# Feed-forward hidden dimension cut into five slices, with a smaller shared activation tile ring

A Trainium2 kernel in Tile, reviewed for correctness before it was run.

## The reference

~~~python
import jax, jax.numpy as jnp
from jax import lax
import numpy as np
D_MODEL = 2048
BATCH = 1
SEQ = 256
DEPTH = 1
EPS = 1e-6
A_HEADS = 16
A_KV_HEADS = 4
A_HEAD_DIM = 64
A_WIDTH = A_HEADS * A_HEAD_DIM
A_KV_WIDTH = A_KV_HEADS * A_HEAD_DIM
WINDOW = 128
BLOCK = 128
ROT_DIM = A_HEAD_DIM // 4
ROPE_THETA = 500000.0
B_HEADS = 8
B_KEY_DIM = 128
B_VAL_DIM = 128
B_KEY_WIDTH = B_HEADS * B_KEY_DIM
B_WIDTH = B_HEADS * B_VAL_DIM
CHUNK = 64
FF_DIM = 5632
PLE_DIM = 256
SPLITS = (A_WIDTH, A_KV_WIDTH, A_KV_WIDTH, B_KEY_WIDTH, B_KEY_WIDTH, B_WIDTH, B_WIDTH, D_MODEL, D_MODEL)
IN_DIM = A_WIDTH + 2 * A_KV_WIDTH + 2 * B_KEY_WIDTH + 2 * B_WIDTH + 2 * D_MODEL
kernel_name = "hybrid_swa_sink_hgrn2_macaron_ple"
def rmsnorm(x, w):
    x32 = x.astype(jnp.float32)
    y = x32 * lax.rsqrt(jnp.mean(x32 * x32, axis=-1, keepdims=True) + EPS)
    return (y * w.astype(jnp.float32)).astype(x.dtype)
def swiglu(h, w_gate, w_up, w_down):
    return (jax.nn.silu(h @ w_gate) * (h @ w_up)) @ w_down
def partial_rope(t, positions):
    t32 = t.astype(jnp.float32)
    rot, rest = t32[..., :ROT_DIM], t32[..., ROT_DIM:]
    inv_freq = jnp.power(jnp.float32(ROPE_THETA), -jnp.arange(0, ROT_DIM, 2, dtype=jnp.float32) / ROT_DIM)
    ang = positions.astype(jnp.float32)[..., None] * inv_freq
    cos, sin = jnp.cos(ang)[:, :, None, :], jnp.sin(ang)[:, :, None, :]
    x1, x2 = rot[..., :ROT_DIM // 2], rot[..., ROT_DIM // 2:]
    out = jnp.concatenate([x1 * cos - x2 * sin, x2 * cos + x1 * sin, rest], axis=-1)
    return out.astype(t.dtype)
def sliding_window_attention(q, k, v, sinks):
    b, s = q.shape[0], q.shape[1]
    nb = s // BLOCK
    g = A_HEADS // A_KV_HEADS
    qb = q.reshape(b, nb, BLOCK, A_KV_HEADS, g, A_HEAD_DIM)
    kb = k.reshape(b, nb, BLOCK, A_KV_HEADS, A_HEAD_DIM)
    vb = v.reshape(b, nb, BLOCK, A_KV_HEADS, A_HEAD_DIM)
    def with_prev(t):
        prev = jnp.pad(t[:, :-1], ((0, 0), (1, 0), (0, 0), (0, 0), (0, 0)))
        return jnp.concatenate([prev, t], axis=2)
    kk, vv = with_prev(kb), with_prev(vb)
    scale = A_HEAD_DIM ** -0.5
    scores = jnp.einsum('bnqhgd,bnkhd->bnhgqk', qb, kk).astype(jnp.float32) * scale
    qi = jnp.arange(BLOCK)[:, None]
    kj = jnp.arange(2 * BLOCK)[None, :]
    dist = qi + BLOCK - kj
    blk = jnp.arange(nb)[:, None, None]
    allowed = (dist >= 0) & (dist < WINDOW) & ((blk > 0) | (kj >= BLOCK))
    scores = jnp.where(allowed[None, :, None, None], scores, -jnp.inf)
    sink = sinks.astype(jnp.float32).reshape(A_KV_HEADS, g)[None, None, :, :, None, None]
    m = jnp.maximum(jnp.max(scores, axis=-1, keepdims=True), sink)
    e = jnp.exp(scores - m)
    denom = jnp.sum(e, axis=-1, keepdims=True) + jnp.exp(sink - m)
    probs = (e / denom).astype(v.dtype)
    o = jnp.einsum('bnhgqk,bnkhd->bnqhgd', probs, vv)
    return o.reshape(b, s, A_WIDTH)
def hgrn2_chunk_step(state, inp):
    q, k, v, log_f = inp
    cum = jnp.cumsum(log_f, axis=2)
    causal = jnp.tril(jnp.ones((CHUNK, CHUNK), dtype=bool))
    diff = cum[:, :, :, None, :] - cum[:, :, None, :, :]
    decay = jnp.exp(jnp.where(causal[None, None, :, :, None], diff, -jnp.inf))
    scores = jnp.einsum('bhtd,bhsd,bhtsd->bhts', q, k, decay)
    o = scores @ v + jnp.einsum('bhtd,bhde->bhte', q * jnp.exp(cum), state)
    last = cum[:, :, -1:, :]
    new_state = jnp.exp(last[:, :, 0, :])[..., None] * state + jnp.einsum('bhsd,bhse->bhde', k * jnp.exp(last - cum), v)
    return new_state, o
def hgrn2(q_pre, f_pre, i_in, lb):
    b, s = q_pre.shape[0], q_pre.shape[1]
    nc = s // CHUNK
    f32 = f_pre.astype(jnp.float32)
    q = jax.nn.silu(q_pre.astype(jnp.float32))
    log_f = jnp.logaddexp(jnp.log(lb), jnp.log1p(-lb) + jax.nn.log_sigmoid(f32))
    k = (1.0 - lb) * jax.nn.sigmoid(-f32)
    v = i_in.astype(jnp.float32)
    def to_chunks(t):
        return t.reshape(b, nc, CHUNK, B_HEADS, t.shape[-1]).transpose(1, 0, 3, 2, 4)
    state0 = jnp.zeros((b, B_HEADS, B_KEY_DIM, B_VAL_DIM), jnp.float32)
    _, o = lax.scan(hgrn2_chunk_step, state0, (to_chunks(q), to_chunks(k), to_chunks(v), to_chunks(log_f)))
    return o.transpose(1, 0, 3, 2, 4).reshape(b, s, B_HEADS, B_VAL_DIM)
def setup_inputs(seed: int = 0) -> dict:
    key = jax.random.key(seed)
    ks = jax.random.split(key, 24)
    def nrm(k, shape, fan_in):
        return jax.random.normal(k, shape, jnp.float32) * fan_in ** -0.5
    def gain(k, shape):
        return 1.0 + 0.02 * jax.random.normal(k, shape, jnp.float32)
    return {
        "x": jax.random.normal(ks[0], (BATCH, SEQ, D_MODEL), jnp.float32),
        "p": jax.random.normal(ks[1], (DEPTH, BATCH, SEQ, PLE_DIM), jnp.float32),
        "positions": jnp.broadcast_to(jnp.arange(SEQ, dtype=jnp.int32), (BATCH, SEQ)),
        "ffn1_norm": gain(ks[2], (DEPTH, D_MODEL)),
        "ffn1_w_gate": nrm(ks[3], (DEPTH, D_MODEL, FF_DIM), D_MODEL),
        "ffn1_w_up": nrm(ks[4], (DEPTH, D_MODEL, FF_DIM), D_MODEL),
        "ffn1_w_down": nrm(ks[5], (DEPTH, FF_DIM, D_MODEL), FF_DIM),
        "mix_norm": gain(ks[6], (DEPTH, D_MODEL)),
        "w_in": nrm(ks[7], (DEPTH, D_MODEL, IN_DIM), D_MODEL),
        "attn_sinks": 0.5 * jax.random.normal(ks[8], (DEPTH, A_HEADS), jnp.float32),
        "hgrn_lower_bound": 0.1 * jax.random.normal(ks[9], (DEPTH + 1, B_KEY_WIDTH), jnp.float32),
        "hgrn_norm": gain(ks[10], (DEPTH, B_WIDTH)),
        "w_up_a": nrm(ks[11], (DEPTH, A_WIDTH, D_MODEL), A_WIDTH),
        "w_up_b": nrm(ks[12], (DEPTH, B_WIDTH, D_MODEL), B_WIDTH),
        "w_out": nrm(ks[13], (DEPTH, D_MODEL, D_MODEL), D_MODEL),
        "ffn2_norm": gain(ks[14], (DEPTH, D_MODEL)),
        "ffn2_w_gate": nrm(ks[15], (DEPTH, D_MODEL, FF_DIM), D_MODEL),
        "ffn2_w_up": nrm(ks[16], (DEPTH, D_MODEL, FF_DIM), D_MODEL),
        "ffn2_w_down": nrm(ks[17], (DEPTH, FF_DIM, D_MODEL), FF_DIM),
        "ple_norm": gain(ks[18], (DEPTH, D_MODEL)),
        "ple_w_gate": nrm(ks[19], (DEPTH, D_MODEL, D_MODEL), D_MODEL),
        "ple_w_proj": nrm(ks[20], (DEPTH, PLE_DIM, D_MODEL), PLE_DIM),
        "final_norm": gain(ks[21], (D_MODEL,)),
    }
def reference(x, p, positions, ffn1_norm, ffn1_w_gate, ffn1_w_up, ffn1_w_down, mix_norm, w_in,
              attn_sinks, hgrn_lower_bound, hgrn_norm, w_up_a, w_up_b, w_out, ffn2_norm,
              ffn2_w_gate, ffn2_w_up, ffn2_w_down, ple_norm, ple_w_gate, ple_w_proj, final_norm):
    b, s = x.shape[0], x.shape[1]
    offsets = np.cumsum(SPLITS)[:-1].tolist()
    lb_all = jnp.cumsum(jax.nn.softmax(hgrn_lower_bound.astype(jnp.float32), axis=0), axis=0)
    for l in range(DEPTH):
        h = rmsnorm(x, ffn1_norm[l])
        x = x + 0.5 * swiglu(h, ffn1_w_gate[l], ffn1_w_up[l], ffn1_w_down[l])
        h = rmsnorm(x, mix_norm[l])
        proj = h @ w_in[l]
        q_a, k_a, v_a, q_b, f_b, i_b, og_b, gate_a, gate_b = jnp.split(proj, offsets, axis=-1)
        q_a = partial_rope(q_a.reshape(b, s, A_HEADS, A_HEAD_DIM), positions)
        k_a = partial_rope(k_a.reshape(b, s, A_KV_HEADS, A_HEAD_DIM), positions)
        v_a = v_a.reshape(b, s, A_KV_HEADS, A_HEAD_DIM)
        out_a = sliding_window_attention(q_a, k_a, v_a, attn_sinks[l])
        lb = lb_all[l].reshape(B_HEADS, B_KEY_DIM)
        o_b = hgrn2(q_b.reshape(b, s, B_HEADS, B_KEY_DIM), f_b.reshape(b, s, B_HEADS, B_KEY_DIM),
                    i_b.reshape(b, s, B_HEADS, B_VAL_DIM), lb)
        o_b = rmsnorm(o_b, hgrn_norm[l].reshape(B_HEADS, B_VAL_DIM)).astype(x.dtype)
        out_b = (o_b * jax.nn.silu(og_b.reshape(b, s, B_HEADS, B_VAL_DIM))).reshape(b, s, B_WIDTH)
        merged = jax.nn.sigmoid(gate_a) * (out_a @ w_up_a[l]) + jax.nn.sigmoid(gate_b) * (out_b @ w_up_b[l])
        x = x + merged @ w_out[l]
        h = rmsnorm(x, ffn2_norm[l])
        x = x + 0.5 * swiglu(h, ffn2_w_gate[l], ffn2_w_up[l], ffn2_w_down[l])
        g = jax.nn.sigmoid(rmsnorm(x, ple_norm[l]) @ ple_w_gate[l])
        x = x + g * (p[l].astype(x.dtype) @ ple_w_proj[l])
    return rmsnorm(x, final_norm)
_drawn_inputs = setup_inputs
def setup_inputs(seed=0):
    import zlib
    import numpy as np
    out = dict(_drawn_inputs(seed))
    spreads = {}
    factors = {'ffn1_norm': 6.663,
     'mix_norm': 6.206,
     'attn_sinks': 200.0,
     'hgrn_lower_bound': 8.0,
     'hgrn_norm': 24.31,
     'ffn2_norm': 25.191,
     'ple_norm': 200.0,
     'final_norm': 21.088,
     'p': 3.05,
     'ple_w_gate': 13.026,
     'ple_w_proj': 3.04}
    for name, (base, spread) in spreads.items():
        noise = np.random.default_rng([zlib.crc32(name.encode()), seed]).standard_normal(out[name].shape)
        drawn = base * np.exp(spread * noise) if base else spread * noise
        out[name] = __import__('jax').numpy.asarray(drawn.astype(out[name].dtype))
    for name, factor in factors.items():
        out[name] = (out[name] * factor).astype(out[name].dtype)
    return out
~~~

## The kernel before

This version passed the check below.

~~~python
import math
from contextlib import ExitStack
import numpy as np
import concourse.bass as bass
import concourse.tile as tile
from concourse import mybir
from concourse._compat import with_exitstack
F32 = mybir.dt.float32
F32R = mybir.dt.float32r
I32 = mybir.dt.int32
U8 = mybir.dt.uint8
AF = mybir.ActivationFunctionType
ALU = mybir.AluOpType
AX = mybir.AxisListType
P = 128
D = 2048
S = 256
KC = D // P
FF = 5632
EPS = 1e-6
LEVELS = (1, 2, 4, 8, 16, 32, 64)
AHEAD = 4
ACTS = 17
PRIO = 3000
class Weights:
    def __init__(self, tc, pool, order, aps):
        self.tc, self.nc, self.pool = tc, tc.nc, pool
        self.order, self.aps = order, aps
        self.done = 0
        self.used = 0
        self.ready = {}
        self.delayed = []
        self.queues = [[], []]
    def later(self, n, fn):
        self.delayed.append([n, fn])
    def pump(self):
        for d in self.delayed:
            d[0] -= 1
        due = [d for d in self.delayed if d[0] <= 0]
        self.delayed = [d for d in self.delayed if d[0] > 0]
        for _, fn in due:
            fn()
        for q, width in zip(self.queues, (1, 2)):
            for task in q[:width]:
                try:
                    next(task)
                except StopIteration:
                    q.remove(task)
    def drain(self):
        while self.delayed or any(self.queues):
            self.pump()
    def prep(self, parts=1):
        nc = self.nc
        i = self.done
        prio = PRIO if i > 12 else 0
        self.done += 1
        name, idx = self.order[i]
        src = self.aps[name]
        for j in idx:
            src = src[j]
        with self.tc.high_priority(offset=prio):
            raw = self.pool.tile([P, 1024], F32, tag="raw", name=f"raw{i}", bufs=6)
            hi = self.pool.tile([P, 1024], F32R, tag="whi", name=f"whi{i}", bufs=5)
            lo = self.pool.tile([P, 1024], F32R, tag="wlo", name=f"wlo{i}", bufs=5)
            n = 1024 // parts
            for p in range(parts):
                c = slice(p * n, (p + 1) * n)
                nc.sync.dma_start(raw[:, c], src[:, c])
                nc.scalar.copy(hi[:, c], raw[:, c])
                nc.vector.tensor_tensor(lo[:, c], raw[:, c], hi[:, c].bitcast(F32), op=ALU.subtract)
        self.ready[i] = (hi, lo)
    def next(self, key):
        i = self.used
        assert self.order[i] == key, (self.order[i], key)
        self.used += 1
        while self.done < min(i + 1 + AHEAD, len(self.order)):
            self.prep()
        self.pump()
        return self.ready.pop(i)
FF_SLICES = [(0, 6), (6, 11)]
MIX = (
    ("i", 0), ("fq", 0), ("fq", 1), ("og", 0), ("kv", 0), ("fq", 2),
    ("q", 0), ("fq", 3), ("q", 1), ("i", 1), ("og", 1),
)
GATES = ((0, 1), (), (2,), (3,))
def weight_order():
    order = []
    def add(name, *idx):
        order.append((name, tuple(idx)))
    def block(name, nb, kg1=8, kg0=0):
        for kg in range(kg0, kg1):
            add(name, kg, nb)
    def ffn(n):
        for a, b in FF_SLICES:
            for c in range(a, b):
                block(f"ffn{n}_gate", c)
                block(f"ffn{n}_up", c)
            for nb in range(4):
                block(f"ffn{n}_down", nb, 2 * b, 2 * a)
    ffn(1)
    for what, j in MIX:
        if what == "fq":
            for h in (2 * j, 2 * j + 1):
                for w in ("w_f", "w_q"):
                    for hh in range(2):
                        add(w, h, hh)
        else:
            block({"i": "w_i", "kv": "w_kv", "q": "w_qa", "og": "w_og"}[what], j)
    for nb in range(4):
        for g in GATES[nb]:
            block("w_ga", g)
            block("w_gb", g)
        block("w_ua", nb, 4)
        block("w_ub", nb, 4)
    for nb in range(4):
        block("w_out", nb)
    ffn(2)
    for nb in range(4):
        block("ple_proj", nb, 1)
        block("ple_gate", nb)
    return order
@with_exitstack
def decoder_layer(ctx: ExitStack, tc: tile.TileContext, io, out):
    nc = tc.nc
    const = ctx.enter_context(tc.tile_pool(name="const", bufs=1))
    sb = ctx.enter_context(tc.tile_pool(name="sb", bufs=1))
    psum = ctx.enter_context(tc.tile_pool(name="psum", bufs=1, space=bass.MemoryType.PSUM))
    def acc(name):
        return psum.tile([P, 512], F32, tag="acc", name=name, bufs=4)
    def misc(shape, name):
        return psum.tile(shape, F32, tag="misc", name=name, bufs=4)
    counter = [0]
    def uid(s):
        counter[0] += 1
        return f"{s}_{counter[0]}"
    def atile(shape=(P, 2, 2, S), dt=F32R, name="act"):
        return sb.tile(list(shape), dt, tag="act", name=uid(name), bufs=ACTS)
    def etile(shape=(P, 512), name="e"):
        return sb.tile(list(shape), F32, tag="e", name=uid(name), bufs=4)
    def gtile(shape=(P, 2, S), name="g"):
        return sb.tile(list(shape), F32, tag="g", name=uid(name), bufs=3)
    ident = const.tile([P, P], F32, name="ident")
    vecs = const.tile([P, 72], F32, name="vecs")
    ones = const.tile([P, P], F32, name="ones")
    nhalf = const.tile([P, 4], F32, name="nhalf")
    nc.gpsimd.memset(nhalf, -0.5)
    nc.gpsimd.memset(ones, 1.0)
    warm = const.tile([P, 4], F32, name="warm")
    nc.scalar.activation(warm, nhalf, AF.Silu)
    nc.scalar.dma_start(vecs, io["vecs"])
    gains = {n: vecs[:, i * KC:(i + 1) * KC] for i, n in enumerate(("ffn1", "mix", "ffn2", "ple"))}
    hgain = vecs[:, 64:72]
    x = [[sb.tile([P, 512], F32, tag=f"x{t}{nb}", name=f"x{t}{nb}") for nb in range(4)] for t in range(2)]
    W = Weights(tc, sb, weight_order(), io)
    def new_hT(stage):
        return [sb.tile([P, 4, 2, S], F32R, tag=f"hT{g}", name=f"hT{stage}{g}") for g in range(4)]
    def split_scaled(dst, src, g, vector=False):
        if vector:
            nc.vector.tensor_scalar(dst[:, 0], src, g, None, op0=ALU.mult)
        else:
            nc.scalar.activation(dst[:, 0], src, AF.Copy, scale=g)
        nc.vector.scalar_tensor_tensor(dst[:, 1], src, g, dst[:, 0].bitcast(F32), op0=ALU.mult, op1=ALU.subtract)
    def square_sum(ss, src):
        junk = etile([P, 512], name="junk")
        nc.scalar.activation(junk[:, 0:src.shape[1]], src, AF.Square, accum_out=ss)
    def inv_rms(ss, stage):
        r = const.tile([P, ss.shape[1]], F32, name=f"rstd{stage}")
        nc.vector.tensor_reduce(r, ss, axis=AX.X, op=ALU.add)
        nc.vector.tensor_scalar(r, r, 1.0 / D, EPS, op0=ALU.mult, op1=ALU.add)
        nc.gpsimd.tensor_tensor(r, r, nhalf[:, 0:ss.shape[1]], op=ALU.pow)
        return r
    def broadcast_cols(r, stage):
        dg = gtile([P, 2, P], name="dg")
        ps = misc([P, S], uid("rb"))
        for t in range(2):
            nc.vector.tensor_scalar(dg[:, t], ident, r[:, t:t + 1], None, op0=ALU.mult)
            nc.tensor.matmul(ps[:, t * P:(t + 1) * P], ones, dg[:, t], start=True, stop=True)
        rB = sb.tile([P, S], F32, tag="rB", name=f"rB{stage}", bufs=1)
        nc.scalar.copy(rB, ps)
        return rB
    def block_a(name, nb, stat, kgs=8, kg0=0, bank=acc):
        ps = [bank(uid("pa")) for _ in range(2)]
        for j in range(kgs):
            parts = [v.rearrange("p (c n) -> p c n", c=2) for v in W.next((name, (kg0 + j, nb)))]
            mm_a(ps, parts, stat, j, (0, 1), j == kgs - 1)
        return ps
    def mm_a(ps, parts, stat, j, ts, last, cols=slice(0, 512)):
        hi, lo = (v[:, :, cols] for v in parts)
        for c in range(2):
            ks = stat(2 * j + c)
            for t in ts:
                tok = slice(t * P, (t + 1) * P)
                nc.tensor.matmul(ps[t], ks[:, 0, tok], hi[:, c], start=(j == 0 and c == 0), stop=False)
                nc.tensor.matmul(ps[t], ks[:, 1, tok], hi[:, c], start=False, stop=False)
        for c in range(2):
            ks = stat(2 * j + c)
            for t in ts:
                tok = slice(t * P, (t + 1) * P)
                nc.tensor.matmul(ps[t], ks[:, 0, tok], lo[:, c], start=False, stop=(last and c == 1))
    def chunk_b(name, f, mov, halves=2):
        ps = acc(uid("pb"))
        for j in range(halves):
            hi, lo = W.next((name, (f, j)))
            hi, lo = (v.rearrange("p (c n) -> p c n", c=8) for v in (hi, lo))
            for c0 in (0, 4):
                k = 8 * j + c0
                mm_b(ps, hi[:, c0:c0 + 4], lo[:, c0:c0 + 4], lambda c: mov(k + c), k == 0, k + 4 == 8 * halves)
        return ps
    def mm_b(ps, hi, lo, mov, first, last):
        for c in range(4 - last):
            nc.tensor.matmul(ps, hi[:, c], mov(c), start=(first and c == 0), stop=False)
        for c in range(4):
            nc.tensor.matmul(ps[:, 0:S], lo[:, c], mov(c)[:, 0], start=False, stop=False)
        if last:
            nc.tensor.matmul(ps, hi[:, 3], mov(3), start=False, stop=True)
    def evac_b(dst, ps, rB=None):
        nc.scalar.copy(dst, ps[:, S:2 * S])
        nc.vector.tensor_tensor(dst, ps[:, 0:S], dst, op=ALU.add)
        if rB is not None:
            nc.vector.tensor_tensor(dst, dst, rB, op=ALU.mult)
    def split(dst, src):
        nc.scalar.copy(dst[:, 0], src)
        nc.vector.tensor_tensor(dst[:, 1], src, dst[:, 0].bitcast(F32), op=ALU.subtract)
    def transpose_split(dst, srcs, kp):
        pt = misc([P, 2, S], uid("tp"))
        for c in range(2):
            for t in range(2):
                i = 2 * kp + c
                nc.tensor.transpose(pt[:, c, t * P:(t + 1) * P], srcs[t][:, i * P:(i + 1) * P], ident)
        nc.scalar.copy(dst[:, :, 0], pt)
        nc.vector.tensor_tensor(dst[:, :, 1], pt, dst[:, :, 0].bitcast(F32), op=ALU.subtract)
    def ffn(n, hT, r_of, on_block):
        stat = lambda k: hT[k // 4][:, k % 4]
        for a, b in FF_SLICES:
            acts = {}
            for c in range(a, b):
                pg = block_a(f"ffn{n}_gate", c, stat)
                e = [etile(name="ff") for _ in range(2)]
                early = n == 1 and c == 0
                if early:
                    for t in range(2):
                        nc.scalar.copy(e[t], pg[t])
                        pg[t] = e[t]
                else:
                    r = r_of()
                    for t in range(2):
                        nc.scalar.activation(e[t], pg[t], AF.Silu, scale=r[:, t:t + 1])
                pu = block_a(f"ffn{n}_up", c, stat)
                if early:
                    r = r_of()
                    for t in range(2):
                        nc.scalar.activation(e[t], pg[t], AF.Silu, scale=r[:, t:t + 1])
                for t in range(2):
                    nc.vector.scalar_tensor_tensor(e[t], pu[t], r[:, t:t + 1], e[t], op0=ALU.mult, op1=ALU.mult)
                for kp in range(2):
                    acts[2 * c + kp] = at = atile()
                    W.later(3 + kp, lambda at=at, e=e, kp=kp: transpose_split(at, e, kp))
            for nb in range(4):
                ps = block_a(f"ffn{n}_down", nb, lambda k: acts[2 * a + k // 2][:, k % 2], 2 * (b - a), 2 * a)
                for t in range(2):
                    nc.vector.scalar_tensor_tensor(x[t][nb], ps[t], 0.5, x[t][nb], op0=ALU.mult, op1=ALU.add)
                if b == FF_SLICES[-1][1]:
                    on_block(nb)
    def next_stage(stage, gain):
        ss = const.tile([P, 2, 4], F32, name=f"ss{stage}")
        hT = new_hT(stage)
        r = []
        def chunks(nb, kp):
            pt = misc([P, 2, S], uid("tx"))
            for c in range(2):
                for t in range(2):
                    i = 2 * kp + c
                    nc.tensor.transpose(pt[:, c, t * P:(t + 1) * P], x[t][nb][:, i * P:(i + 1) * P], ident)
            for c in range(2):
                f = 4 * nb + 2 * kp + c
                split_scaled(hT[nb][:, 2 * kp + c], pt[:, c], gain[:, f:f + 1])
        def on_block(nb):
            for kp in range(2):
                W.later(2 + kp, lambda kp=kp: chunks(nb, kp))
            for t in range(2):
                square_sum(ss[:, t, nb:nb + 1], x[t][nb])
            if nb == 3:
                r.append(inv_rms(ss, stage))
        return hT, on_block, r
    hT = new_hT("f1")
    ss = const.tile([P, 2, 4], F32, name="ssf1")
    def load_xt(i):
        xt = gtile(name="xt")
        nc.sync.dma_start(xt, io["xT"][:, 2 * i:2 * i + 2, :])
        for c in range(2):
            k = 2 * i + c
            split_scaled(hT[k // 4][:, k % 4], xt[:, c], gains["ffn1"][:, k:k + 1], vector=(c == 1 and i < 3))
    def load_in_order(dst, src):
        tc.keep_in_program_order(nc.sync.dma_start(dst, src))
    load_xt(0)
    W.prep(parts=2)
    load_xt(1)
    for i in range(2, 5):
        W.prep()
        load_xt(i)
    for i in range(5, 8):
        W.later(i - 4, lambda i=i: load_xt(i))
    def load_x(t, nb):
        load_in_order(x[t][nb], io["x"][t, nb])
        square_sum(ss[:, t, nb:nb + 1], x[t][nb])
    load_in_order(ident, io["ident"])
    for nb in range(4):
        for t in range(2):
            W.later(5 + 2 * nb + t, lambda t=t, nb=nb: load_x(t, nb))
    first = []
    def r_first():
        if not first:
            first.append(inv_rms(ss, "f1"))
        return first[0]
    lmask = const.tile([P, 8, 64], U8, name="lmask")
    pmask = const.tile([P, P], U8, name="pmask")
    cpT = const.tile([P, 2, P], F32, name="cpT")
    sink = const.tile([P, 16], F32, name="sink")
    neg = const.tile([P, 1], F32, name="neg")
    hlb = const.tile([P, 8, 2], F32, name="hlb")
    pos = const.tile([P, 2], I32, name="pos")
    freq = const.tile([P, 8], F32, name="freq")
    lb = const.tile([P, 8], F32, name="lb")
    omlb = const.tile([P, 8], F32, name="omlb")
    cs = const.tile([P, 2, 2, 16], F32, name="cs")
    def mix_constants():
        for t_, n_ in ((cpT, "cpT"), (sink, "sink"), (hlb, "hlb"), (pos, "pos"), (freq, "freq")):
            load_in_order(t_, io[n_])
        nc.gpsimd.memset(neg, -3.0e38)
        wide = atile([P, 512], I32, name="wide")
        load_in_order(wide, io["masks"][:, 0:512])
        nc.vector.tensor_copy(lmask.rearrange("p a s -> p (a s)"), wide)
        wide = atile([P, P], I32, name="wide")
        load_in_order(wide, io["masks"][:, 512:640])
        nc.vector.tensor_copy(pmask, wide)
        lmx = const.tile([P, 8], F32, name="lmx")
        nc.vector.tensor_tensor(lmx, hlb[:, :, 0], hlb[:, :, 1], op=ALU.max)
        nc.vector.tensor_tensor(hlb, hlb, lmx.unsqueeze(2).to_broadcast([P, 8, 2]), op=ALU.subtract)
        nc.scalar.activation(hlb, hlb, AF.Exp)
        nc.vector.tensor_tensor(lmx, hlb[:, :, 0], hlb[:, :, 1], op=ALU.add)
        nc.vector.reciprocal(lmx, lmx)
        nc.vector.tensor_tensor(lb, hlb[:, :, 0], lmx, op=ALU.mult)
        nc.vector.tensor_scalar(omlb, lb, -1.0, 1.0, op0=ALU.mult, op1=ALU.add)
        ang = const.tile([P, 2, 8], F32, name="ang")
        rnd = const.tile([P, 2, 8], F32, name="rnd")
        big = const.tile([P, 2, 8], F32, name="big")
        part = const.tile([P, 2, 8], F32, name="part")
        posf = const.tile([P, 2], F32, name="posf")
        nc.vector.tensor_copy(posf, pos)
        for t in range(2):
            nc.vector.tensor_scalar(ang[:, t], freq, posf[:, t:t + 1], None, op0=ALU.mult)
        two_pi = 2.0 * math.pi
        pieces = []
        rest = two_pi
        for _ in range(5):
            m, e = math.frexp(rest)
            p_ = math.ldexp(math.floor(m * 128) / 128, e)
            pieces.append(p_)
            rest -= p_
        pieces.append(float(np.float32(rest)))
        magic = 12582912.0
        def turns(dst, src, mul):
            nc.vector.tensor_scalar(dst, src, 1.0 / (two_pi * mul), magic, op0=ALU.mult, op1=ALU.add)
            nc.vector.tensor_scalar(dst, dst, -magic, None, op0=ALU.add)
        def less(a, src, n, mul, i):
            nc.vector.scalar_tensor_tensor(a, n, -pieces[i] * mul, src, op0=ALU.mult, op1=ALU.add)
        turns(big, ang, 4096.0)
        for i in range(4):
            less(part, part if i else ang, big, 4096.0, i)
        turns(rnd, part, 1.0)
        for of_big, i in ((1, 0), (1, 1), (1, 2), (0, 0), (0, 1), (1, 3), (0, 2), (1, 4), (0, 3), (1, 5), (0, 4), (0, 5)):
            less(ang, ang, big if of_big else rnd, 4096.0 if of_big else 1.0, i)
        turns(rnd, ang, 1.0)
        for i in range(6):
            less(ang, ang, rnd, 1.0, i)
        pi_lim = 3.1415925
        nc.vector.tensor_scalar(ang, ang, pi_lim, -pi_lim, op0=ALU.min, op1=ALU.max)
        nc.vector.scalar_tensor_tensor(rnd, ang, -1.0, ang, op0=ALU.mult, op1=ALU.max)
        nc.vector.tensor_scalar(rnd, rnd, -1.0, math.pi / 2, op0=ALU.mult, op1=ALU.add)
        for t in range(2):
            nc.scalar.activation(cs[:, t, 0, 0:8], rnd[:, t], AF.Sin)
            nc.scalar.activation(cs[:, t, 1, 0:8], ang[:, t], AF.Sin)
            nc.vector.tensor_copy(cs[:, t, :, 8:16], cs[:, t, :, 0:8])
    W.later(60, mix_constants)
    mhT, on_block, mrs = next_stage("mx", gains["mix"])
    ffn(1, hT, r_first, on_block)
    hT = mhT
    mr = mrs[0]
    rB = []
    W.later(4, lambda: rB.append(broadcast_cols(mr, "mx")))
    mov_h = lambda k: hT[k // 4][:, k % 4]
    def nat(ps, func=AF.Copy):
        d = atile([P, 2, 512], F32, name="nat")
        for t in range(2):
            nc.scalar.activation(d[:, t], ps[t], func, scale=mr[:, t:t + 1])
        return d
    vb, og = {}, {}
    out_b = [None] * 4
    out_a = [None] * 4
    def rope(q, t, heads):
        v = q.rearrange("p (h d) -> p h d", d=64)[:, 0:heads, 0:16]
        tmp = gtile([P, 2, 8, 16], name="rope")
        for i in range(2):
            nc.vector.tensor_tensor(tmp[:, i, 0:heads], v, cs[:, t, i].unsqueeze(1).to_broadcast([P, heads, 16]), op=ALU.mult)
        nc.vector.tensor_tensor(v[:, :, 0:8], tmp[:, 0, 0:heads, 0:8], tmp[:, 1, 0:heads, 8:16], op=ALU.subtract)
        nc.vector.tensor_tensor(v[:, :, 8:16], tmp[:, 0, 0:heads, 8:16], tmp[:, 1, 0:heads, 0:8], op=ALU.add)
    kvn = []
    kT = []
    def kv_block(ps):
        kds = []
        both = nat(ps)
        for t in range(2):
            n = both[:, t]
            kvn.append(n)
            rope(n, t, 4)
            kd = etile([P, 4, 2, 64], name="kd")
            nc.vector.tensor_copy(kd, n[:, 0:256].rearrange("p (h d) -> p h d", d=64).unsqueeze(2).to_broadcast([P, 4, 2, 64]))
            kds.append(kd)
        yield
        yield
        k2 = atile(dt=F32, name="kT")
        kT.extend(k2[:, i] for i in range(2))
        for t in range(2):
            pt = misc([P, 4, P], uid("kt"))
            for g in range(4):
                nc.tensor.transpose(pt[:, g], kds[t][:, g].rearrange("p a d -> p (a d)"), ident)
            for i in range(2):
                nc.scalar.copy(kT[i][:, :, t * P:(t + 1) * P], pt[:, 2 * i:2 * i + 2])
            yield
    def q_block(ps, j):
        both = nat(ps)
        ns = [both[:, t] for t in range(2)]
        for t in range(2):
            rope(ns[t], t, 8)
        yield
        yield
        q2 = atile(dt=F32, name="qT")
        qT = [q2[:, i] for i in range(2)]
        for t in range(2):
            pt = misc([P, 4, P], uid("qt"))
            for i in range(4):
                nc.tensor.transpose(pt[:, i], ns[t][:, i * P:(i + 1) * P], ident)
            for i in range(2):
                nc.scalar.copy(qT[i][:, :, t * P:(t + 1) * P], pt[:, 2 * i:2 * i + 2])
            yield
        for i in range(2):
            for t in range(2):
                W.queues[1].append(attend(qT[i], 2 * j + i, t))
    def attend(qT, g, t):
        if t == 0:
            out_a[g] = atile(name="oa")
        s = etile([P, 4, P], name="s")
        tok = slice(t * P, (t + 1) * P)
        n = P * (t + 1)
        banks = [misc([P, 2, S], uid("sc")) for _ in range(2)]
        for j in range(2):
            for par in range(2):
                part = slice(par * 64, par * 64 + 64)
                nc.tensor.matmul(banks[par][:, j, 0:n], qT[part, j, tok], kT[g // 2][part, g % 2, 0:n], start=True, stop=True)
        for par in range(2):
            sp = s[:, par::2]
            ps = banks[par]
            nc.scalar.copy(sp, ps[:, :, t * P:t * P + P])
            other = ps[:, :, 0:P] if t else neg.unsqueeze(1).to_broadcast([P, 2, P])
            nc.vector.copy_predicated(sp, pmask.unsqueeze(1).to_broadcast([P, 2, P]), other)
        st = sb.tile([P, 4, 4], F32, tag="stat", name=uid("st"), bufs=4)
        snk = sink[:, 4 * g:4 * g + 4]
        mx, sm, es = st[:, 0], st[:, 1], st[:, 2]
        nc.vector.tensor_reduce(mx, s, axis=AX.X, op=ALU.max)
        nc.vector.scalar_tensor_tensor(mx, mx, 0.125, snk, op0=ALU.mult, op1=ALU.max)
        nc.vector.tensor_tensor(es, snk, mx, op=ALU.subtract)
        nc.vector.tensor_scalar(mx, mx, -1.0, None, op0=ALU.mult)
        for hh in range(4):
            nc.scalar.activation(s[:, hh], s[:, hh], AF.Exp, scale=0.125, bias=mx[:, hh:hh + 1], accum_out=sm[:, hh:hh + 1])
        nc.scalar.activation(es, es, AF.Exp)
        nc.vector.tensor_tensor(sm, sm, es, op=ALU.add)
        nc.vector.reciprocal(sm, sm)
        nc.vector.tensor_tensor(s, s, sm.unsqueeze(2).to_broadcast([P, 4, P]), op=ALU.mult)
        yield
        yield
        yield
        pt = misc([P, 4, P], uid("pt"))
        for hh in range(4):
            nc.tensor.transpose(pt[:, hh], s[:, hh], ident)
        cur = gtile([P, 4, P], name="cur")
        if t == 0:
            nc.scalar.copy(cur, pt)
        else:
            prev = gtile([P, 4, P], name="prev")
            nc.vector.tensor_tensor(cur, pt, cpT[:, 0].unsqueeze(1).to_broadcast([P, 4, P]), op=ALU.mult)
            nc.vector.tensor_tensor(prev, pt, cpT[:, 1].unsqueeze(1).to_broadcast([P, 4, P]), op=ALU.mult)
        yield
        yield
        po = misc([P, 2, P], uid("po"))
        col = slice(256 + g * 64, 256 + g * 64 + 64)
        for par in range(2):
            dst = po[par * 64:par * 64 + 64]
            nc.tensor.matmul(dst, kvn[t][:, col], cur[:, par::2], start=True, stop=(t == 0))
            if t == 1:
                nc.tensor.matmul(dst, kvn[0][:, col], prev[:, par::2], start=False, stop=True)
        for pr in range(2):
            o = out_a[g][:, pr]
            nc.scalar.copy(o[:, 0, tok], po[:, pr])
            nc.vector.tensor_tensor(o[:, 1, tok], po[:, pr], o[:, 0, tok].bitcast(F32), op=ALU.subtract)
    sTs = {}
    def hgrn_scores(z, j):
        zf, zq = z[:, 0], z[:, 1]
        zs = atile(dt=F32, name="zs")
        zp = zs[:, 0]
        sg = etile([P, 2, S], name="sg")
        nc.scalar.activation(zp, zf, AF.Sigmoid)
        nc.scalar.activation(zf, zf, AF.Sigmoid, scale=-1.0)
        nc.scalar.activation(sg, zq, AF.Sigmoid)
        nc.vector.tensor_tensor(zq, zq, sg, op=ALU.mult)
        for i in range(2):
            h = slice(2 * j + i, 2 * j + i + 1)
            nc.vector.tensor_scalar(zp[:, i], zp[:, i], omlb[:, h], lb[:, h], op0=ALU.mult, op1=ALU.add)
            nc.vector.tensor_scalar(zf[:, i], zf[:, i], omlb[:, h], None, op0=ALU.mult)
        k, q, f = (v.rearrange("p a s -> p (a s)") for v in (zf, zq, zp))
        sc = sb.tile([P, 4, 64], F32, tag="sc", name=uid("sc"), bufs=2)
        sT = zs[:, 1].rearrange("p a (b c) -> p (a b) c", c=P)
        sX = sb.tile([P, 2, P], F32, tag="sX", name=uid("sX"), bufs=4)
        sTs[j] = (sT, sX)
        nc.gpsimd.memset(sc, 0.0)
        nc.gpsimd.memset(sT[64:128], 0.0)
        yield
        yield
        yield
        for li in range(-1, len(LEVELS)):
            l = LEVELS[li] if li >= 0 else 1
            ps = misc([P, 4, 64], uid("lv"))
            for i in range(4):
                if l < 64:
                    for a in range(2):
                        c = slice(i * P + a * 64, i * P + a * 64 + 64)
                        nc.tensor.matmul(ps[a * 64:a * 64 + 64, i], k[:, c], q[:, c], start=True, stop=True)
                else:
                    c = i * P
                    nc.tensor.matmul(ps[0:64, i], k[:, c:c + 64], q[:, c + 64:c + P], start=True, stop=True)
            if l < 64:
                nc.vector.copy_predicated(sc, lmask[:, li + 1].unsqueeze(1).to_broadcast([P, 4, 64]), ps)
            else:
                nc.scalar.copy(sT[0:64, :, 64:P], ps[0:64])
            if li < 0:
                nc.vector.tensor_tensor(q, q, f, op=ALU.mult)
            else:
                half = lambda v, u: v.rearrange("p (n u l) -> p n u l", u=2, l=l)[:, :, u, :]
                n = 512 // (2 * l)
                tot = [half(f, u)[:, :, l - 1:l] for u in range(2)]
                nc.vector.tensor_tensor(half(k, 0), half(k, 0), tot[1].to_broadcast([P, n, l]), op=ALU.mult)
                nc.vector.tensor_tensor(half(q, 1), half(q, 1), tot[0].to_broadcast([P, n, l]), op=ALU.mult)
                if l < 64:
                    nc.vector.tensor_tensor(tot[1], tot[1], tot[0], op=ALU.mult)
            yield
        for a in range(2):
            c = slice(a * 64, a * 64 + 64)
            nc.scalar.copy(sT[c, :, c], sc[c])
        ps = misc([P, 2, P], uid("lx"))
        for i in range(2):
            c = i * S
            nc.tensor.matmul(ps[:, i], k[:, c:c + P], q[:, c + P:c + S], start=True, stop=True)
        nc.scalar.copy(sX, ps)
    def hgrn_out(j):
        sT, sX = sTs.pop(j)
        po = misc([P, 4, P], uid("ho"))
        nb = j // 2
        col = [slice(((2 * j + i) % 4) * P, ((2 * j + i) % 4) * P + P) for i in range(2)]
        for i in range(2):
            nc.tensor.matmul(po[:, 2 * i], sT[:, 2 * i], vb[nb][:, 0, col[i]], start=True, stop=True)
            nc.tensor.matmul(po[:, 2 * i + 1], sT[:, 2 * i + 1], vb[nb][:, 1, col[i]], start=True, stop=False)
            nc.tensor.matmul(po[:, 2 * i + 1], sX[:, i], vb[nb][:, 0, col[i]], start=False, stop=True)
        o = etile([P, 4, P], name="ho")
        ss = sb.tile([P, 4], F32, tag="hss", name=uid("hss"), bufs=2)
        for i in range(4):
            nc.scalar.activation(o[:, i], po[:, i], AF.Square, accum_out=ss[:, i:i + 1])
        nc.vector.tensor_scalar(ss, ss, 1.0 / P, EPS, op0=ALU.mult, op1=ALU.add)
        nc.gpsimd.tensor_tensor(ss, ss, nhalf, op=ALU.pow)
        for i in range(4):
            nc.vector.scalar_tensor_tensor(o[:, i], po[:, i], ss[:, i:i + 1], og[nb][:, i % 2, col[i // 2]], op0=ALU.mult, op1=ALU.mult)
        yield
        yield
        yield
        pt = misc([P, 2, S], uid("hp"))
        for i in range(4):
            nc.tensor.transpose(pt[:, i // 2, (i % 2) * P:(i % 2) * P + P], o[:, i], ident)
        out_b[j] = atile(name="ob")
        for i in range(2):
            h = 2 * j + i
            split_scaled(out_b[j][:, i], pt[:, i], hgain[:, h:h + 1])
    for what, j in MIX:
        if what == "fq":
            z = atile(dt=F32, name="z")
            for i in range(2):
                pf = chunk_b("w_f", 2 * j + i, mov_h)
                pq = chunk_b("w_q", 2 * j + i, mov_h)
                evac_b(z[:, 0, i], pf, rB[0])
                evac_b(z[:, 1, i], pq, rB[0])
            W.queues[0].append(hgrn_scores(z, j))
        elif what == "i":
            vb[j] = nat(block_a("w_i", j, mov_h))
        elif what == "og":
            og[j] = nat(block_a("w_og", j, mov_h), AF.Silu)
            W.queues[0].extend(hgrn_out(h) for h in (2 * j, 2 * j + 1))
        elif what == "kv":
            W.queues[1].append(kv_block(block_a("w_kv", j, mov_h)))
        elif what == "q":
            W.queues[1].append(q_block(block_a("w_qa", j, mov_h), j))
    mT = {}
    sga, sgb = {}, {}
    fhT, on_block, frs = next_stage("f2", gains["ffn2"])
    for nb in range(4):
        for g in GATES[nb]:
            sga[g] = nat(block_a("w_ga", g, mov_h), AF.Sigmoid)
            sgb[g] = nat(block_a("w_gb", g, mov_h), AF.Sigmoid)
        if nb == 0:
            W.drain()
        a, b = sga.pop(nb), sgb.pop(nb)
        e = [etile(name="mg") for _ in range(2)]
        pa = block_a("w_ua", nb, lambda k: out_a[k // 2][:, k % 2], 4)
        for t in range(2):
            nc.vector.tensor_tensor(e[t], pa[t], a[:, t], op=ALU.mult)
        pb = block_a("w_ub", nb, lambda k: out_b[k // 2][:, k % 2], 4)
        for t in range(2):
            nc.vector.tensor_tensor(b[:, t], pb[t], b[:, t], op=ALU.mult)
            nc.vector.tensor_tensor(e[t], e[t], b[:, t], op=ALU.add)
        for kp in range(2):
            mT[2 * nb + kp] = m = atile(name="mT")
            W.later(3 + kp, lambda m=m, e=e, kp=kp: transpose_split(m, e, kp))
    for nb in range(4):
        ps = block_a("w_out", nb, lambda k: mT[k // 2][:, k % 2])
        for t in range(2):
            nc.vector.tensor_tensor(x[t][nb], ps[t], x[t][nb], op=ALU.add)
        on_block(nb)
    hT, on_block, prs = next_stage("pl", gains["ple"])
    ffn(2, fhT, lambda: frs[0], on_block)
    praw = gtile(name="praw")
    nc.scalar.dma_start(praw, io["pT"])
    pT = atile(name="pT")
    for c in range(2):
        split(pT[:, c], praw[:, c])
    fn = []
    for i in range(2):
        f_ = atile([P, 2, 512], F32, name="fn")
        for c in range(2):
            nc.scalar.dma_start(f_[:, c], io["fn"][:, (2 * i + c) * 512:(2 * i + c + 1) * 512])
            fn.append(f_[:, c])
    ss = const.tile([P, 2, 5], F32, name="ssend")
    hstat = lambda k: hT[k // 4][:, k % 4]
    def gate_add(t, nb, pg, pp, c):
        sg = gtile([P, 512], name="sgp")
        nc.scalar.activation(sg[:, c], pg, AF.Sigmoid, scale=pr[:, t:t + 1])
        nc.vector.tensor_tensor(sg[:, c], pp, sg[:, c], op=ALU.mult)
        nc.vector.tensor_tensor(x[t][nb][:, c], sg[:, c], x[t][nb][:, c], op=ALU.add)
    pr = prs[0]
    for nb in range(3):
        pp = block_a("ple_proj", nb, lambda k: pT[:, k], kgs=1, bank=lambda n: misc([P, 512], n))
        pg = block_a("ple_gate", nb, hstat)
        for t in range(2):
            gate_add(t, nb, pg[t], pp[t], slice(0, 512))
            square_sum(ss[:, t, nb:nb + 1], x[t][nb])
            nc.vector.tensor_tensor(x[t][nb], x[t][nb], fn[nb], op=ALU.mult)
    pp = block_a("ple_proj", 3, lambda k: pT[:, k], kgs=1, bank=lambda n: misc([P, 512], n))
    quads = [[(acc(uid("pa")) if t == 0 else misc([P, 512], uid("pa")))[:, 0:256] for _ in range(2)] for t in range(2)]
    halves = [slice(0, 256), slice(256, 512)]
    pieces = []
    for j in range(8):
        hi, lo = W.next(("ple_gate", (j, 3)))
        pieces.append([v.rearrange("p (c n) -> p c n", c=2) for v in (hi, lo)])
        if j < 4:
            for c in range(2):
                mm_a([quads[t][c] for t in range(2)], pieces[j], hstat, j, (0, 1), False, halves[c])
    for t in range(2):
        for c, cols in enumerate(halves):
            for j in range(4, 8):
                mm_a([q[c] for q in quads], pieces[j], hstat, j, (t,), j == 7, cols)
            with tc.high_priority(offset=2000):
                gate_add(t, 3, quads[t][c], pp[t][:, cols], cols)
        for c, cols in enumerate(halves):
            square_sum(ss[:, t, 3 + c:4 + c], x[t][3][:, cols])
            nc.vector.tensor_tensor(x[t][3][:, cols], x[t][3][:, cols], fn[3][:, cols], op=ALU.mult)
        r = inv_rms(ss[:, t:t + 1], f"end{t}")
        for nb in range(4):
            rows = out[t * P:(t + 1) * P, nb * 512:(nb + 1) * 512]
            if nb % 2 == 0:
                nc.vector.tensor_scalar(x[t][nb], x[t][nb], r[:, 0:1], None, op0=ALU.mult)
            else:
                nc.scalar.activation(x[t][nb], x[t][nb], AF.Copy, scale=r[:, 0:1])
            nc.sync.dma_start(rows, x[t][nb])
def _pack_a(w):
    k, n = w.shape
    return w.reshape(k // 256, 2, P, n // 512, 512).transpose(0, 3, 2, 1, 4).reshape(k // 256, n // 512, P, 1024)
def _pack_b(w):
    k, f = w.shape
    return w.reshape(k // 1024, 8, P, f // P, P).transpose(3, 0, 2, 1, 4).reshape(f // P, k // 1024, P, 1024)
def _masks():
    i = np.arange(P)
    s, t = i[:, None] % 64, i[None, 0:64]
    lm = [s == t]
    for l in LEVELS:
        lm.append((s // (2 * l) == t // (2 * l)) & (s % (2 * l) < l) & (t % (2 * l) >= l))
    lm = np.concatenate(lm + [i[None, :] > i[:, None]], axis=1).astype(np.int32)
    cp = np.stack([i[:, None] <= i[None, :], i[:, None] > i[None, :]], 1).astype(np.float32)
    return lm, cp
def _layout(a):
    a = {k: np.asarray(v) for k, v in a.items()}
    d = {}
    x = a["x"][0]
    d["x"] = x.reshape(2, P, 4, 512).transpose(0, 2, 1, 3)
    d["xT"] = x.T.reshape(KC, P, S).transpose(1, 0, 2)
    d["pT"] = a["p"][0, 0].T.reshape(2, P, S).transpose(1, 0, 2)
    d["pos"] = a["positions"][0].reshape(2, P).T
    cols = [a[n][0].reshape(KC, P).T for n in ("ffn1_norm", "mix_norm", "ffn2_norm", "ple_norm")]
    d["vecs"] = np.concatenate(cols + [a["hgrn_norm"][0].reshape(8, P).T], axis=1)
    for n in (1, 2):
        for part in ("gate", "up", "down"):
            d[f"ffn{n}_{part}"] = _pack_a(a[f"ffn{n}_w_{part}"][0])
    w = a["w_in"][0]
    d["w_qa"] = _pack_a(w[:, 0:1024])
    d["w_kv"] = _pack_a(w[:, 1024:1536])
    d["w_q"] = _pack_b(w[:, 1536:2560])
    d["w_f"] = _pack_b(w[:, 2560:3584])
    d["w_i"] = _pack_a(w[:, 3584:4608])
    d["w_og"] = _pack_a(w[:, 4608:5632])
    d["w_ga"] = _pack_a(w[:, 5632:7680])
    d["w_gb"] = _pack_a(w[:, 7680:9728])
    d["w_ua"] = _pack_a(a["w_up_a"][0])
    d["w_ub"] = _pack_a(a["w_up_b"][0])
    d["w_out"] = _pack_a(a["w_out"][0])
    d["ple_gate"] = _pack_a(a["ple_w_gate"][0])
    d["ple_proj"] = _pack_a(a["ple_w_proj"][0])
    d["sink"] = np.broadcast_to(a["attn_sinks"][0][None, :], (P, 16))
    d["hlb"] = a["hgrn_lower_bound"].reshape(2, 8, P).transpose(2, 1, 0)
    d["fn"] = np.broadcast_to(a["final_norm"][None, :], (P, D))
    d["masks"], d["cpT"] = _masks()
    d["ident"] = np.eye(P, dtype=np.float32)
    d["freq"] = np.broadcast_to(
        np.power(np.float32(500000.0), -np.arange(0, 16, 2, dtype=np.float32) / np.float32(16))[None, :], (P, 8)
    )
    return {k: np.ascontiguousarray(v) for k, v in d.items()}
def kernel(**inputs):
    import concourse.bacc as _bacc
    from concourse.bass_utils import run_bass_kernel_spmd as _run
    nc = _bacc.Bacc("TRN2", target_bir_lowering=False, num_devices=1)
    arrays, io = {}, {}
    for name, arr in _layout(inputs).items():
        arrays[f"in_{name}"] = arr
        io[name] = nc.dram_tensor(f"in_{name}", arr.shape, mybir.dt.from_np(arr.dtype), kind="ExternalInput").ap()
    out = nc.dram_tensor("out_0", (S, D), F32, kind="ExternalOutput").ap()
    with tile.TileContext(nc) as tc:
        decoder_layer(tc, io, out)
    r = _run(nc, [arrays], core_ids=[0])
    return r.results[0]["out_0"].reshape(1, S, D)
~~~

## The change

The two feed-forward layers process their eleven 512-wide hidden chunks in slices, keep one slice's transposed activations in SBUF, and add its down-projection into `x` before starting the next. The change uses five slices of three or two chunks in place of two slices of six and five, so at most six activation tiles are held at once. With that pressure gone, the shared `act` tag drops from 17 slots to 16, which saves 4 KiB per partition. The weight order and the compute loop both follow `FF_SLICES`, so the rest of the kernel is untouched.

~~~diff
--- before.py
+++ after.py
@@ -19,9 +19,9 @@
 FF = 5632
 EPS = 1e-6
 LEVELS = (1, 2, 4, 8, 16, 32, 64)
 AHEAD = 4
-ACTS = 17
+ACTS = 16
 PRIO = 3000
 class Weights:
     def __init__(self, tc, pool, order, aps):
         self.tc, self.nc, self.pool = tc, tc.nc, pool
@@ -76,9 +76,9 @@
         while self.done < min(i + 1 + AHEAD, len(self.order)):
             self.prep()
         self.pump()
         return self.ready.pop(i)
-FF_SLICES = [(0, 6), (6, 11)]
+FF_SLICES = [(0, 3), (3, 5), (5, 7), (7, 9), (9, 11)]
 MIX = (
     ("i", 0), ("fq", 0), ("fq", 1), ("og", 0), ("kv", 0), ("fq", 2),
     ("q", 0), ("fq", 3), ("q", 1), ("i", 1), ("og", 1),
 )
~~~

## The check

The check is the build for the chip, then a run in the instruction-level simulator with its race detector on. The run must end, and the outputs must be finite and agree with the reference within bounds. The ways it can end:

A. it passes
B. a data race: two accesses to the same memory (SBUF, PSUM or DRAM) that nothing orders, a PSUM bank conflict among them
C. a semaphore race: a wait that different increments can meet, or an increment or clear that is not ordered with a wait and can change what the wait sees
D. deadlock or hang: instructions wait on each other for ever, whether the build finds the cycle, the simulator stops, or the run times out
E. NaN or inf turns up in an output or on the way
F. wrong values: finite, but they differ from the reference by more than the check allows
G. a read of memory that was never written or still holds another tile's data, or an access out of bounds
H. the build refuses the kernel: no space, an operand or instruction that the hardware rules do not allow, or a check of the builder such as low-precision accumulation
I. the chip stops the program with an error

## The review, before the run

**Slots of the `act` tag (highest risk).** The tag is shared by FFN activations, `wide`, `nat`, `z`, `zs`, `kT`, `qT`, `out_a`, `out_b`, `mT`, `pT` and `fn`. First writes within a tag follow code order. It is therefore enough that, at every first write in code order, at most 15 other tiles still have a later use.

- FFN: a slice holds 6 or 4 tiles. The two `wide` tiles of `W.later(60, mix_constants)` now land in slice 0's down blocks (48 gate/up pumps, then 6 per `nb`), giving at most 8.
- Mixer: every MIX entry takes 8 pumps, so pumps run 1 to 88. `hgrn_scores` takes 12 pumps, `hgrn_out` 4, `kv_block` and `q_block` 5, and `attend` 6 with two running together.
  - Around pump 76 the live tiles are `kvn`, `kT`, `out_b[0:2]`, `zs2`, `z3`, `zs3`, `out_a[0:2]`, and q block 1's `both` and `q2`. That is 11.
  - After pump 88 the live tiles are `kvn`, `out_b[0:2]`, `zs2`, `zs3`, `out_a[0:3]`, `vb[1]` and `og[1]`, about 10. Counting `kT` and `q2` beside them gives no more than 12.
  - `out_a[3]` is written at pump 90, `out_b[2]` at 92 and `out_b[3]` at 96. `sga[0]` follows, when `vb[1]`, `og[1]` and `zs3` have had their last use at 93.
- Gates: `nb=0` holds 8 outputs plus 4 gates, which is 12. `nb=2` holds 8 + `mT[0:4]` + 2, which is 14.
- `nb=3` is the peak. `mT[4]` and `mT[5]` are written at pumps 3 and 4 of the `w_ga` block, before `sga[3]` and `sgb[3]`. That gives 4 + 4 + 6 + 2 = 16, exactly `ACTS`.
- `sga[2]` and `sgb[2]` are dead by then, because the transposes into `mT[4]` read `e`, which already consumed them.
- The next request, `mT[6]`, comes at pump 3 of `w_out`. All readers of `out_a`, `out_b`, `sga[3]` and `sgb[3]` precede it in code. There is no slack, but also no cycle.
- `w_out` holds 8 `mT` tiles. FFN2's first activation comes after their last read. The tail holds `pT` and two `fn` tiles.

**Transposes against down-projection reads.** `W.later(3 + kp, ...)` runs at pumps 3 and 4 after a chunk's up block. `block_a` calls `W.next`, which pumps, before `mm_a` calls `stat`. In a two-chunk slice, down `nb=0` has `kgs=4`. Step `j=2` reads `acts[2a+2]`, emitted in that step's pump, and `j=3` reads `acts[2a+3]`, emitted in its own pump. A slice of two is the shortest that works, and none is shorter. The three-chunk slice reads its last tiles at `j=4,5`, so it is safe.

**Weight order.** `block(f"ffn{n}_down", nb, 2 * b, 2 * a)` matches `block_a(..., 2 * (b - a), 2 * a)` key for key. The slices cover chunks 0 to 10 once, which is 22 down groups. The assertion in `next` holds.

**`on_block`.** It fires only when `b == 11`. Four pumps per `nb` leave room for the laters at 2 and 3. The new `hT` tiles reuse slots whose last gate/up readers precede these down blocks. `rstd` is made at `nb == 3` as before.

**`e` tag (4 slots).** The two tiles of chunk 10 are transposed at `j=2,3` of down `nb=0`, before the `junk` tiles are requested.

**Early loads.** The last `load_x` is due at pump 12. `r_first` is needed after pump 16, and `x` is first updated after pump 48.

**PSUM.** Each down block opens its own group with `start` in a fresh bank. As the Trainium skill's PSUM page says, a first matmul with that flag clears the bank's written bits, so shorter groups behave the same. `acc` and `misc` use at most 4 banks each, as before.

**Synchronisation.** No manual semaphores exist. The waits between conflicting accesses come from tracked tile accesses.

**Numerics.** `x` takes five fp32 additions in place of two, each with fp32 rounding only. The hi/lo split products are the same.

**Space.** SBUF use shrinks by 4 KiB per partition, and no operand form changes.

The place that deserves the least trust is `sgb[3]`, which takes the sixteenth of sixteen slots. The two-chunk slice's just-in-time transpose comes second.

A 92%, B 1%, C 0.5%, D 4%, E 0.5%, F 1%, G 0.5%, H 0.4%, I 0.1%

Forecast: A

## The result

The version passed the check.

## An earlier try

An earlier version of this change deadlocked:

~~~text
DeadlockException: Deadlock detected!
Tile nat_431_9854 (needed by I-9855, InstActivation from kernel.py::395) is waiting for a slot of tag 'act' of pool 'sb' (bufs=14); all of that tag's slots are held by mT_399_9050, mT_400_9051, mT_409_9222, mT_410_9223, mT_425_9692, mT_426_9693, oa_279_7255, oa_303_7490, oa_335_7891, oa_354_8085, ob_245_6679, ob_253_6811, ob_377_8326, ob_382_8427.
Tile pa_437_10008 (needed by I-10016, InstMatmult from kernel.py::193) is waiting for a slot of tag 'acc' of pool 'psum' (bufs=4); all of that tag's slots are held by pa_427_9694, pa_428_9695, pa_432_9857, pa_433_9858.
Tile whi445_10029 (needed by I-10032, InstTensorCopy from kernel.py::69) is waiting for a slot of tag 'whi' of pool 'sb' (bufs=5); all of that tag's slots are held by whi440_9932, whi441_9950, whi442_9968, whi443_9986, whi444_10011.
Tile raw451_10140 (needed by I-10143, InstDMACopy from kernel.py::68) is waiting for a slot of tag 'raw' of pool 'sb' (bufs=6); all of that tag's slots are held by raw445_10028, raw446_10046, raw447_10064, raw448_10086, raw449_10104, raw450_10122.
[cut]
~~~

From that version to this one:

~~~diff
--- before.py
+++ after.py
@@ -20,7 +20,7 @@
 EPS = 1e-6
 LEVELS = (1, 2, 4, 8, 16, 32, 64)
 AHEAD = 4
-ACTS = 14
+ACTS = 16
 PRIO = 3000
 class Weights:
     def __init__(self, tc, pool, order, aps):
~~~

## Which parts matter

Each of these was run through the same check:

- the change without its part at lines 23 to 23 (from `ACTS = 17`) of the kernel before: passed the check
- the change without its part at lines 80 to 80 (from `FF_SLICES = [(0, 6), (6, 11)]`) of the kernel before: passed the check

## Why

**The `act` ring at the last gate block decides.** First writes within a tag follow code order, so the peak is where the most tiles still have a later reader.

In the `nb = 3` trip of the gate loop these are:
- four `out_a` tiles, last read by the `w_ua` block of that trip;
- four `out_b` tiles, last read by its `w_ub` block;
- six `mT` tiles, read later by `w_out`.

That is 14. The trip then writes `sga[3]` and `sgb[3]`, which makes 16, and `ACTS = 16` covers it. `sga[2]` and `sgb[2]` do not count, because `e[t]` consumed them before the transposes that fill `mT[4]` and `mT[5]`.

**The earlier try confirms the first fourteen.** It had the same slices and `ACTS = 14`. Its 14 holders are six `mT`, four `oa` and four `ob` tiles.

Counting `uid` calls on from `mT_425` and `mT_426`, made at the end of the `nb = 2` trip:
- `pa_427` and `pa_428` are the `w_ga` banks;
- two transposes take 429 and 430;
- `nat_431` is `sga[3]`;
- `pa_432` and `pa_433` are the `w_gb` banks, and 434 is `sgb[3]`;
- two `mg` tiles take 435 and 436;
- `pa_437` is the first `w_ua` bank.

In code order the 14 holders are written first, then `nat_431`, then the `w_ua`, `w_ub` and `w_out` reads that would free them. So `nat_431` waits for slots that only later code releases.

That later code is stuck as well. `pa_437` comes after `pa_427`, `pa_428`, `pa_432` and `pa_433`, which fill all four `acc` slots. The first two of those are read by the activations that write `nat_431`.

The weight lines agree. Counting `weight_order`, items 440 to 443 are `w_ua` of `nb = 3` and 444 is the first of `w_ub`, and exactly `whi440` to `whi444` are held.

**The slices were not what made 16 possible.** `ACTS = 16` with the old `FF_SLICES` passed, and so did the new slices with 17. The old first slice held 12 activation tiles, below the gate peak. The two parts are independent down to 16.

**Transposes against down-projection reads.** `W.later(3 + kp, ...)` fires at the third and fourth pump after the up block. `block_a` calls `W.next`, which pumps, before `mm_a` reads.

In a two-chunk slice the last chunk's tiles are `acts[2a+2]` and `acts[2a+3]`, read at `j = 2` and `j = 3`. Each is emitted in that same step, just ahead of its read. A one-chunk slice would read `acts[2a]` at `j = 0`, before its first write; that is not run.

**Weight order.** `weight_order` and `ffn` both walk `FF_SLICES` with the same `2 * b` and `2 * a`, so the assertion in `next` holds. Changing only one of them would trip it (not run).

**Accumulation.** Each down block starts its own bank group with `start=(j == 0 and c == 0)` and adds into `x`. Five fp32 additions in place of two stayed within bounds.

**What stays open.** `ACTS = 15` is not run. By reading, it may also complete. Once `nat_431` has a slot, `pa_427` and `pa_428` are released and `w_ua` can use their banks. Its reads would then free the `out_a` tiles while `sgb[3]` waits. `ACTS = 14` with the old slices is not run either. No speed was shown.

## On a chip

The simulator pass leaves open whether the values stay within bounds on silicon. The Trainium skill's page on ScalarE activation LUTs says `exp` and its kin come from piecewise cubics with measurable error, and no chip run of this kernel is shown. The change itself adds no new instruction form; that rests on the code.

## The review in hindsight

The forecast was right. The step that decided it was "`nb=3` is the peak", with "4 + 4 + 6 + 2 = 16, exactly `ACTS`". The earlier try's holder list contains exactly the first three terms, and its waiter is the first of the last two. The two-chunk slice was also worked through pump by pump, which closed the other real risk.

Two points could be sharper. "There is no slack" is true of the code-order count, but it can be read as a necessary bound, while the review had set that count up as a sufficient one ("It is therefore enough"). It did not ask whether `w_ua` could run past a waiting `sgb[3]`. The `acc` ring shows that this may be possible at 15 slots, while at 14 it is not. `ACTS = 15` is not run.

The review also did not weigh the intent's claim "With that pressure gone". The old slices held at most 12 FFN tiles and never set the peak, and the run with them at `ACTS = 16` passed.

## What to carry to other kernels

When a slot count of a shared tag is lowered, count the live tiles at every first write in code order over all phases that use the tag, not only the phase being edited. If a tile has to wait, follow the readers that would free its slot through every other ring they need, such as the PSUM banks: the earlier try locked because both rings were full. When a loop is cut into shorter slices, recheck each delayed producer against the first step that reads it in the shortest slice.
